# A change to a kernel

A Trainium2 kernel in raw Bass. Each change is traced through the code before it is run; then its result is given, and at the end why.

## The inputs

From the reference program:

~~~python
D_MODEL = 2048
BATCH = 1
SEQ = 256
DEPTH = 1
N_META = 16
SB_HEADS = 8
SB_HEAD_DIM = D_MODEL // 16
SB_WIDTH = SB_HEADS * SB_HEAD_DIM
POOL_WINDOWS = (2, 4, 8, 16)
POOL_GROUPS = len(POOL_WINDOWS)
POOL_WIDTH = D_MODEL // 2
POOL_GROUP_DIM = POOL_WIDTH // POOL_GROUPS
Q_BLOCK = 128
RMS_EPS = 1e-6
IN_SIZES = (SB_WIDTH, SB_WIDTH, SB_WIDTH, SB_WIDTH, POOL_WIDTH, POOL_WIDTH, D_MODEL, D_MODEL)
IN_COLS = sum(IN_SIZES)
CHUNK = 64
RET_HEADS = 8
RET_DK = D_MODEL // 16
RET_DV = D_MODEL // RET_HEADS
GDN_HEADS = 16
GDN_DK = D_MODEL // GDN_HEADS
GDN_DV = D_MODEL // GDN_HEADS
CONV_K = 4
XATTN_HEADS = 4
XATTN_DH = D_MODEL // XATTN_HEADS
MEM_TOKENS = 256
D_FF = 4 * D_MODEL
ROPE_THETA = 10000.0
NORM_EPS = 1e-6
GDN_QKV = 2 * GDN_HEADS * GDN_DK + GDN_HEADS * GDN_DV
IN_SPLITS = (RET_HEADS * RET_DK, RET_HEADS * RET_DK, RET_HEADS * RET_DV, RET_HEADS * RET_DV,
             GDN_QKV, GDN_HEADS, GDN_HEADS, GDN_HEADS * GDN_DV, D_MODEL, D_MODEL)
def setup_inputs(seed=0):
    out = dict(first_inputs(seed))
    for name, value in second_inputs(seed + 1).items():
        if name != "x":
            out[name + "_2"] = value
    return out
def setup_inputs(seed=0):
    import zlib
    import numpy as np
    out = dict(_drawn_inputs(seed))
    spreads = {}
    factors = {'norm_gain': 4.155,
     'norm_mix_g_2': 3.348,
     'ret_gn_g_2': 8.0,
     'gdn_norm_g_2': 8.0,
     'norm_x_g_2': 8.0,
     'norm_mem_g_2': 8.0,
     'norm_ffn_g_2': 13.912,
     'norm_final_g_2': 7.729}
    for name, (base, spread) in spreads.items():
        noise = np.random.default_rng([zlib.crc32(name.encode()), seed]).standard_normal(out[name].shape)
        drawn = base * np.exp(spread * noise) if base else spread * noise
        out[name] = jnp.asarray(drawn.astype(out[name].dtype))
    for name, factor in factors.items():
        out[name] = (out[name] * factor).astype(out[name].dtype)
    return out
~~~

## The kernel

This version passes the check below. Parts that the changes do not touch are left out, as marked.

~~~python
import numpy as np
import concourse.bass as bass
from concourse import mybir
ALU = mybir.AluOpType
ACT = mybir.ActivationFunctionType
F32 = mybir.dt.float32
F32R = mybir.dt.float32r
I32 = mybir.dt.int32
P = P_ = 128
D = 2048
NT = 16
T = 256
META = 16
L = T + META
UNIT = 2048
PI = float(np.pi)
def pairs():
    out = []
    def add(tag, i, src, c0, nu=2, r0=0, kt=8, nc=256):
        out.append((tag, i, src, r0, c0, nu, kt, nc))
# ... lines 21 to 24 left out
    for n, tag in enumerate("qkv"):
# ... lines 26 to 37 left out
    for h in range(4):
        add("rq", h, "w_in_2", 256 * h)
        add("rk", h, "w_in_2", 1024 + 256 * h)
        add("rv", h, "w_in_2", 2048 + 512 * h, nu=4, kt=4, nc=512)
        add("rg", h, "w_in_2", 4096 + 512 * h, nu=4, kt=4, nc=512)
        add("gta", h, "w_in_2", 14368 + 512 * h, nu=4, kt=4, nc=512)
    add("gab", 0, "w_in_2", 12288, nu=1, kt=16, nc=32)
    for h in range(8):
# ... lines 46 to 48 left out
        if h % 2 == 0:
            add("gz", h // 2, "w_in_2", 12320 + 512 * (h // 2), nu=4, kt=4, nc=512)
        else:
            add("gtb", h // 2, "w_in_2", 16416 + 512 * (h // 2), nu=4, kt=4, nc=512)
    for j in range(8):
        add("mk", j, "w_xkv_2", 256 * j)
    for j in range(4):
        add("mv", j, "w_xkv_2", 2048 + 512 * j, nu=4, kt=4, nc=512)
# ... lines 57 to 62 left out
    for b in range(8):
        for j in range(4):
            add("f1", (b, j), "w_ff1_2", 1024 * b + 256 * j)
        for j in range(4):
            add("f2", (b, j), "w_ff2_2", 512 * j, nu=2, r0=1024 * b, kt=4, nc=512)
# ... lines 68 to 78 left out
TURNS = {("u", 0), ("rq", 0), ("mk", 0), ("wo2", 0), ("xq", 0), ("xo", 0), ("f1", (0, 0))}
# ... lines 80 to 91 left out
def constants():
    c = np.zeros((P, NCON), np.float32)
    p = np.arange(P)[:, None]
    f = np.arange(P)[None, :]
    r, g, w = p % 64, f[:, 0:64], f[:, 0:32]
    tab = {
        "ident": p == f, "ones": np.ones((P, P)), "nones": -np.ones((P, P)), "ntri": -1.0 * (p >= f),
        "upto": p <= f, "beyond": p > f, "strict": g < r, "below": -1.0 * ((g == r) | ((r % 2 == 1) & (g == r - 1))),
        "eye": p % 64 == f[:, 0:64], "room": np.zeros((P, P)), "mhalf": np.full((P, 4), -0.5), "sgn": np.where(np.arange(P) < 64, -1.0, 1.0)[:, None],
        "invf": (1.0 / (np.float32(10000.0) ** (np.arange(0, 128, 2, dtype=np.float32) / np.float32(128))))[
            np.arange(P) % 64][:, None],
        "eps6": np.full((P, 1), 1e-6), "eps5": np.full((P, 1), 1e-5), "eps12": np.full((P, 1), 1e-12),
# ... lines 104 to 110 left out
    lg = np.log1p(-np.exp2(-5.0 - np.arange(8)))
    dec = np.zeros((P, 8, 384), np.float32)
    n = np.arange(256)
    for mt in range(2):
        m = mt * 128 + np.arange(128)
        w = np.exp(lg[None, :, None] * np.abs(n[None, None, :] - m[:, None, None]))
# ... lines 117 to 121 left out
    return c, dec.reshape(P, 8 * 384)
# ... lines 123 to 144 left out
RAW, SPL = 3, 3
COLS = [(0, 256, 0), (256, 400, 112), (400, 416, 240)]
def make_plan():
    P = Plan()
# ... lines 149 to 152 left out
    P.units, P.pairs = units, []
# ... lines 154 to 166 left out
    def lo_to(n):
        while done["lo"] < min(n, 2 * len(units)):
            j, k = divmod(done["lo"], 2)
# ... lines 170 to 183 left out
    def begin(kind, tag, ready):
        t, idx, src, r0, c0, nu, kt, nc = order[done["pair"]]
# ... lines 186 to 188 left out
        P.pairs.append({"kind": kind, "tag": tag, "idx": idx, "nu": nu, "kt": kt, "nc": nc, "bank": bank, "freed": freed, "ready": ready})
        return P.pairs[-1]
    def unit(half=False, hooks={}, lazy=False, first=None, last=None, ahead=False, late=False, handed=False):
        j = done["unit"]
        done["unit"] += 1
        lo_to(2 * (j + SPL - 1))
        hi_to(j + SPL)
# ... lines 196 to 200 left out
        if half:
            slot()
        if not handed:
            lo_to(2 * (j + SPL) - 1)
        add("mm", (j, 1))
        if first:
            first()
        if last and not late:
            last()
        if ahead:
            hi_to(j + 1 + SPL)
        slot()
        if last and late:
            old = list(tasks)
            last()
            for g in tasks[len(old):]:
                next(g)
        if not lazy:
            lo_to(2 * (j + SPL))
# ... lines 220 to 222 left out
    def pair(kind, tag, ready, evac, half=False, lazy=False, hooks={}, defer=False, ahead=False, late=False, handed=None):
        p = begin(kind, tag, ready)
        full = done["unit"] + p["nu"]
        def read():
            name, value = evac(tag, p["idx"], p["bank"], full)
            main.free(p["bank"], name, value)
        for k in range(p["nu"]):
            end = k == p["nu"] - 1
            unit(half, hooks, lazy and end, read_late if k == 0 else None, (lambda: waiting.append(read)) if end and defer else read if end else None, ahead, late, k == handed)
    def turns(kind, two, ready, half=False, hooks={}):
        ps = [(begin(kind, tag, ready), evac) for tag, evac in two]
        full = done["unit"] + 3
        def read(n):
            def f():
                p, evac = ps[n]
                name, value = evac(p["tag"], p["idx"], p["bank"], full + n)
                main.free(p["bank"], name, value)
            return f
        for k in range(4):
            unit(half, hooks, first=read_late if k == 0 else None, last=read(k - 2) if k > 1 else None)
    def evac(stage, idx, b, full, by="ev", **more):
        s = 0 if stage in ("u", "k", "v", "gab", "res", "rv", "rg", "gta", "gz", "gtb") else up("sum")
        return add(stage, idx, b=b, full=full, sum=s, ev=up(by), **more)
    def emptied(r):
        return ("sum", r["sum"]) if r["sum"] else ("ev", r["ev"])
    first, ready1 = [], [None] * NT
# ... lines 249 to 265 left out
    for pi in range(2):
        t, idx, src, _, c0, nu, kt, nc = order[pi]
        first.append(main.take()[0])
        P.pairs.append({"kind": "W", "tag": t, "idx": idx, "nu": nu, "kt": kt, "nc": nc, "bank": first[pi], "freed": None, "ready": phase1})
# ... lines 270 to 295 left out
    P.sum0 = up("nrm_vec")
# ... lines 297 to 301 left out
    add("ucopy", 0, b=first[0], full=3, c=up("ucopy"))
    main.free(first[0], "ucopy", 1)
# ... lines 304 to 307 left out
    def first_rows():
        evac("u", 0, first[0], 3, pool=up("pooled"))
    def second_read():
        name, value = emptied(evac("u", 1, first[1], 4, pool=up("pooled")))
        main.free(first[1], name, value)
# ... lines 313 to 403 left out
    P.pu_end = done["unit"]
# ... lines 405 to 428 left out
    P.layer1 = P.n["a_lo"]
    phase2 = ("a_lo", [at["a2", k // 2]["lo"] for k in range(NT)])
    late = []
    def nrm(name, k, first, twice=False):
        t, tf = tmp.take() if not first else (None, None)
        r = add("nrm", (name, k), t=t, tf=tf, x=P.xlast.get(k), sq=up("nrm_act", 2 if twice else 1), s=0 if first else up("nrm_vec"))
        if not first:
# ... lines 436 to 444 left out
    P.xlast = {}
    def ev_res(stage, names):
        def f(tag, idx, bs, full):
            j = idx[1] if isinstance(idx, tuple) else idx
            r = evac("res", (stage, idx), bs, full, j=j, before=P.xlast.get(j))
# ... lines 450 to 470 left out
    def early(stage, res, last, keys):
        def f():
            for k in keys:
                add(stage, k, used=last, res=res, hi=up("a_hi"), lo=up("a_lo"))
        return {(last, 0): f}
# ... lines 476 to 492 left out
    def second_half(stage, res, keys, then=None):
        keys, used = list(keys), done["unit"]
        def f(part):
            def g():
                for k in keys[part::2]:
                    add(stage, k, used=used, **res, hi=up("a_hi"), lo=up("a_lo"))
                if then and not part:
# ... lines 500 to 509 left out
        P.mixed = up("nrm_vec")
# ... lines 511 to 516 left out
        P.mix_ready = r["r"]
        yield
        finish("tok", "token")
        P.tok_ready = at["fin", "tok"]["r"]
# ... lines 521 to 527 left out
    P.xn = {}
# ... lines 529 to 535 left out
        for _ in range(4):
# ... lines 537 to 577 left out
    def g_ret(h):
# ... lines 579 to 587 left out
        b1, f1 = side.take()
        r = add("rav", h, b=(b0, b1), bf=(f0, f1), full=up("ret_pe"), v=up("ret_vec", 8), a=up("ret_act", 2))
# ... lines 590 to 609 left out
    for h in range(4):
        if h == 0:
            turns("T", (("rq", ev_rqk(0)), ("rk", ev_rqk(1))), phase3, half=True, hooks=hooks3)
# ... lines 613 to 624 left out
    pair("G", "gab", phase3, ev_gab, half=True)
    P.cacc, P.used = None, {}
# ... lines 627 to 661 left out
        P.cacc = ("cnv_pe", r["full"])
# ... lines 663 to 674 left out
    def g_gdn(h):
        b1, f1 = side.take()
        b2, f2 = side.take()
        r = add("g_dec", h, b1=b1, f1=f1, b2=b2, f2=f2, p1=up("gdn_pe"), p2=up("gdn_pe"), a1=up("gdn_vec"), a2=up("gdn_vec"),
# ... lines 679 to 696 left out
        for d in (2, 4, 8, 16, 32):
            b1, f1 = side.take()
            r = add("g_up", (h, d), x=x, b1=b1, f1=f1, p1=up("gdn_pe"), c=up("gdn_vec", 2), v=up("gdn_vec") if d == 4 else 0)
# ... lines 700 to 711 left out
            b2, f2 = side.take()
            r = add("g_down", (h, d), c=c, b2=b2, f2=f2, p2=up("gdn_pe"), xd=up("gdn_act", 2), n=up("gdn_vec", 2 if d < 32 else 1))
# ... lines 714 to 718 left out
        b1, f1 = side.take()
        r = add("g_up64", h, x=x, b1=b1, f1=f1, p1=up("gdn_pe"), c=up("gdn_vec"))
# ... lines 721 to 723 left out
        b2, f2 = side.take()
        r = add("g_down64", h, c=c, b2=b2, f2=f2, p2=up("gdn_pe"), x=up("gdn_vec"))
# ... lines 726 to 728 left out
        for t_ in range(2):
            b1, f1 = side.take()
            r = add("g_v", (h, t_), b=b1, bf=f1, p=up("gdn_pe"), v=up("gdn_vec"))
            side.free(b1, "gdn_vec", r["v"])
            yield
            b2, f2 = side.take()
            r = add("g_o", (h, t_), b=b2, bf=f2, p=up("gdn_pe"), y=0 if t_ else up("gdn_vec", 2), o=up("gdn_vec"))
# ... lines 736 to 748 left out
        b1, f1 = side.take()
        r = add("g_tr", h, b=b1, bf=f1, p=up("gdn_pe"), m=up("gdn_m"))
# ... lines 751 to 756 left out
    for h in range(8):
        pair("T", "dq", phase3, ev_conv(0), half=True, ahead=h > 0, late=h > 0)
        pair("T", "dk", phase3, ev_conv(1), half=True, ahead=h > 0, late=h > 0)
        pair("T", "dv", phase3, ev_conv(2), half=True, ahead=h > 0, late=h > 0, handed=0 if h else None)
        if h % 2 == 0:
            pair("N", "gz", phase3, ev_gz, half=True, ahead=h > 0)
# ... lines 763 to 777 left out
        def ev_gtb(tag, h_, bs, full):
            if h_ == 3:
                memn(range(4, 8), done["unit"])
            return ev_gtb_all(tag, h_, bs, full)
        pair("N", "gtb", phase3, ev_gtb, half=True, ahead=0 < h < 7, lazy=h == 7, hooks=first_mem if h == 7 else {})
# ... lines 783 to 791 left out
    turns("T", (("mk", ev_plain("mk")), ("mk", ev_plain("mk"))), phase4, half=True, hooks=hooks4)
    for j in range(2, 8):
        pair("T", "mk", phase4, ev_plain("mk"), half=True)
# ... lines 795 to 837 left out
    turns("T", (("xq", ev_xq), ("xq", ev_xq)), phase6, half=True, hooks=hooks6)
    for j in range(2, 8):
        pair("T", "xq", phase6, ev_xq, half=True, hooks=hooks_for(j == 7, "a6", None, range(4)))
    P.xq_end = done["unit"]
# ... lines 842 to 845 left out
    turns("T", (("xo", ev_xo), ("xo", ev_xo)), phase7, half=True)
    for j in range(2, 8):
        pair("T", "xo", phase7, ev_xo, half=True, lazy=j == 7, hooks=hooks_for(j == 7, "a7", "xo", range(8)))
    P.xo_end = done["unit"]
# ... lines 850 to 852 left out
    P.b_end = None
# ... lines 854 to 863 left out
    def ev_f2(tag, i, bs, full):
        r = add("f2", i, b=bs, full=full, ev=up("fadd", 2))
# ... lines 866 to 872 left out
    def ev_f1(tag, i, bs, full):
        t, tf = tmp.take()
        r = evac("f1", i, bs, full, t=t, tf=tf, a=up("f_act"), hi=up("b_hi"), lo=up("b_lo"), b_end=P.b_end)
# ... lines 876 to 880 left out
    for b in range(8):
        if b == 0:
            turns("T", (("f1", ev_f1), ("f1", ev_f1)), phase8, half=True, hooks=hooks8)
        for j in range(2 if b == 0 else 0, 4):
            pair("T", "f1", phase8, ev_f1)
        phase_b = ("b_lo", [at["f1", (b, k // 2)]["lo"] for k in range(8)])
        if b == 7:
            add("tables", 0)
        for j in range(4 if b < 7 else 3):
            rest = {(len(units) - 3, 0): all_weights} if (b, j) == (7, 2) else {}
            pair("N", "f2", phase_b, ev_f2, hooks=rest)
        P.b_end = done["unit"]
    last, u = begin("N", "f2", phase_b), done["unit"]
    P.split = (u, u + 1)
# ... lines 895 to 897 left out
        add("mm", (u + 1, m))
    def last_add(m):
        t, t2 = tmp.take(), tmp.take()
        x = add("f2m", m, b=last["bank"], x=up("fadd"))
        add("fsqm", m, t=t[0], tf=t[1], x=x["x"], s=up("fsq"))
        add("fxgm", m, t=t2[0], tf=t2[1], x=x["x"], g=up("fxg"))
        return t2[0]
    def last_factor(m):
        add("fin5", m, s=up("nrm_vec"), w=up("nrm_vec"), a=up("nrm_act", 2), r=up("nrm_vec", 3))
    def last_out(by, j, m, t=None):
        add("out", (j, m), by=by, t=t, v=up("out_" + by))
    def last_store(by, j, n, m):
        add("store", (j, n, m), by=by, v=P.n["out_" + by])
    last_sum(0)
    t0 = last_add(0)
    last_factor(0)
    last_sum(1)
    last_out("act", 0, 0)
    t1 = last_add(1)
    last_out("vec", 3, 0, t0)
    last_out("act", 1, 0)
    last_store("act", 0, 2, 0)
    last_out("vec", 2, 0)
    last_store("vec", 2, 2, 0)
    last_factor(1)
    last_out("vec", 3, 1, t1)
    last_store("vec", 3, 1, 1)
    last_out("act", 0, 1)
    last_store("act", 0, 1, 1)
    for j in (1, 2):
        last_out("vec", j, 1)
# ... lines 929 to 934 stand in the diff
    sems = {}
    def S(name):
        if name not in sems:
            sems[name] = nc.alloc_semaphore("s_" + name)
        return sems[name]
    base = (nc.sbuf_base + 63) // 64 * 64
    end = nc.sbuf_usable_end
    made = [0]
    def place(off, shape, dt=F32, name=None):
        made[0] += 1
        return nc.alloc_sbuf_tensor_at(name or f"t{made[0]}", shape, dt, offset=off)
    class Arena:
        def __init__(self, off):
            self.off = off
        def get(self, shape, dt=F32, name=None):
            n = 4
            for s in shape[1:]:
                n *= s
            o = self.off
            self.off = o + (n + 63) // 64 * 64
            assert self.off <= end, ("arena", shape, self.off - end)
# ... lines 956 to 963 stand in the diff
    AL = AA[:, :].rearrange("p (k s n) -> p k s n", s=2, n=L)
    AT = AA[:, 0:2 * NT * T].rearrange("p (k s n) -> p k s n", s=2, n=T)
    X = ar.get([P_, NT, T], F32, "X")
    con_off = ar.off
    con = ar.get([P_, NCON], F32, "con")
    vec = ar.get([P_, NVEC], F32, "vec")
    tmps, tmps_r = [], []
    for i in range(4):
        o = ar.off
        tmps.append(ar.get([P_, 512], F32, f"tmp{i}"))
        tmps_r.append(place(o, [P_, 512], F32R))
    ar.off += (A_off - ar.off) % 256
    boff = ar.off
    BB = ar.get([P_, 8, 2, T], F32R, "BB")
    q0 = ar.off
    qT = ar.get([P_, 8, T], name="qT")
    kT = ar.get([P_, 8 * L + 112], name="kT")
    v = ar.get([P_, 3, 1024], name="v")
    Macc_end = ar.off + 4 * NT * T
    Macc = ar.get([P_, NT, T], name="Macc")
    spb = [ar.get([P_, 416], name=f"sp{i}") for i in range(3)]
    ab = [ar.get([P_, 416], name=f"att{i}") for i in range(2)]
    r0 = ar.get([P_, L], name="r0")
    vst = place(Macc_end, [P_, 2 * L + 112], name="vst")
    ar = Arena(q0)
    hs = ar.get([P_, NT, L], name="hs")
    ub = [ar.get([P_, L], name=f"ub{i}") for i in range(2)]
    pa = [ar.get([P_, 2, L], name=f"pa{i}") for i in range(2)]
    pooled = ar.get([P_, 8, T], name="pooled")
    gpool = ar.get([P_, 8, T], name="gpool")
    poolw = ar.get([P_, 8, 256], name="poolw")
    ar = Arena(boff)
    acc0 = ar.get([P_, 2 * L], name="acc0")
    sq0 = [ar.get([P_, 2 * L], name=f"sq{i}") for i in range(2)]
    ar = Arena(boff)
# ... lines 999 to 1028 left out
    ar = Arena(ret_at)
# ... lines 1030 to 1038 left out
    ar = Arena(mark)
# ... lines 1040 to 1042 left out
        return ar.get(list(shape), name=name)
# ... lines 1044 to 1063 left out
    gz.append(ar.get([P_, 512], name="gz_1"))
# ... lines 1065 to 1071 left out
    vpc = [place(o, [P_, 2, 256], name=f"vpc{n}") for n, o in enumerate(vpos)]
    ar = Arena(rest_at)
# ... lines 1074 to 1079 left out
    ar = Arena(set1_at)
# ... lines 1081 to 1086 left out
    ar = Arena(vpos[0])
# ... lines 1088 to 1092 left out
    double = [nc.alloc_psum_tensor(f"double{i}", [P_, 1024], F32) for i in range(2)]
# ... lines 1094 to 1100 left out
    def two(x):
        return x.rearrange("p (a b) -> p a b", a=2)
    def flat(x):
        return x.rearrange("p a b -> p (a b)")
    def f2(x):
        return x[:, :, :].rearrange("p a b -> p (a b)")
    def four(x):
        return x.rearrange("p (a t) b -> p a t b", t=2)
    def bk(b):
        return bank[b][:, :].rearrange("p (a b) -> p a b", a=4)
    def bh(b):
        return bank[b][:, 0:256].rearrange("p (a b) -> p a b", a=4)
    def bc(name):
        return C(name).unsqueeze(1).broadcast_to([P_, 4, CON[name][1]])
    def by_block(x, d):
        return x.rearrange("p (b e) -> p b e", e=d)
    def odd(x, d):
        return x.rearrange("p (b two e) -> p b two e", two=2, e=d)[:, :, 1, :]
    def odds(x, d):
        return x.rearrange("p k (b two e) -> p k b two e", two=2, e=d)[:, :, :, 1, :]
    def col(x, h):
        return x[:, :, 2 * h:2 * h + 2].rearrange("p t h -> p h t").unsqueeze(3).broadcast_to([P_, 2, 2, 128])
    def X2(j):
        return flat(X[:, 2 * j:2 * j + 2, :])
    def half_of(j, k):
        w = units[j][2] * units[j][3] // 2
        return slice(k * w, (k + 1) * w)
    def A2(t, j):
        return AT[:, 2 * j:2 * j + 2, t, :]
    def XT2(j, m):
# ... lines 1131 to 1136 stand in the diff
        return whi[j % SPL][:, o:o + UNIT]
    def lo_of(j):
        o = set_off(j)[1]
        return wlo[j % SPL][:, o:o + UNIT]
    def halves(r):
        return [double[r["b"]][:, m * 512:(m + 1) * 512] for m in range(2)]
    rx = r0[:, META:L].unsqueeze(1).broadcast_to([P_, 2, T])
    c2 = cosb[:, :].unsqueeze(1).broadcast_to([P_, 2, T])
    s2 = sinb[:, :].unsqueeze(1).broadcast_to([P_, 2, T])
    SC = float(512 ** -0.5)
    HS = [k // 2 for k in range(8)] + [4] * 4 + [5] * 4
    HS_AT = [(0, 2), (2, 4), (4, 6), (6, 8), (8, 12), (12, 16)]
    TOKEN = {"mem": (fmem, "nm"), "tok": (ftok, "n2")}
    ROW = {"n1": rs1, "n3": rs, "n4": rs}
    RET_END = P.n["ret_m"]
    gdn_end = at["g_tr", 7]["m"]
    def tensor_program(q):
        asked = {}
        def free(f):
            if f:
                q.wait_ge(S(f[0]), f[1])
        def ones_sum(r, src, n):
            q.matmul(bank[r["b"]][:, 0:n], C("ones"), src, start=True, stop=True, skip_group_check=True).then_inc(S("nrm_pe"), 1)
        def mm_group(out, lhsT, rhs, start=True, stop=True):
            return q.matmul(out, lhsT, rhs, start=start, stop=stop, skip_group_check=True)
        def transpose(out, in_, ident=None):
            return q.transpose(out, in_, C("ident") if ident is None else ident)
        def operand(pr, a):
            if pr["ready"][0] == "b_lo":
                return BB[:, a, :, :]
            if pr["kind"] == "W":
                return AL[:, a, :, :]
# ... lines 1169 to 1174 stand in the diff
            pr = P.pairs[pi]
            kind, out = pr["kind"], double[pr["bank"]]
            if k == 0 and half == 0:
                free(pr["freed"])
            if j < 2:
                q.wait_ge(S("first_lo"), 2 * j + half + 1)
            else:
                q.wait_ge(S("w_lo"), 2 * j + half + 1)
            split = j in P.split
            if split:
                q.wait_ge(S("w_lo"), 2 * j + 2)
            wh = hi_of(j)[:, 0:kt * nc_].rearrange("p (t c) -> p t c", t=kt)
            wl = lo_of(j)[:, 0:kt * nc_].rearrange("p (t c) -> p t c", t=kt)
            for i in range(kt) if split else range(half * kt // 2, (half + 1) * kt // 2):
                a = k * kt + i
                name, ready = pr["ready"]
                if j < 2 and i % 4 == 2:
                    q.wait_ge(S("w_lo"), 2 * j + half + 1)
                if asked.get(name, 0) < ready[a]:
                    asked[name] = ready[a]
                    q.wait_ge(S(name), ready[a])
                both = operand(pr, a)
                hh, hl = both[:, 0, :], both[:, 1, :]
                first, last = k == 0 and i == 0, k == pr["nu"] - 1 and i == kt - 1
                for m in (half,) if split else range(1 if kind == "G" else 2):
                    cs = slice(m * 128, (m + 1) * 128)
                    if kind == "W":
                        o = out[:, m * 512:m * 512 + L]
                        mm_group(o, wh[:, i, cs], hh, start=first, stop=False)
# ... lines 1204 to 1213 stand in the diff
                        ins = mm_group(out[0:n, m * 512:m * 512 + T], wl[:, i, c], hh, start=False, stop=last)
            if split and k:
                ins.then_inc(S("last"), 1)
            elif half == 1:
                ins.then_inc(S("w_used"), 1)
        def s_r0s(_, r):
            free(r["bf"])
            q.wait_ge(S("ld_con"), 16)
            q.wait_ge(S("nrm_vec"), P.sum0)
            ones_sum(r, acc0[:, 0:L], L)
        def s_mix(g, r):
            free(r["bf"])
            q.wait_ge(S("ld_pw"), 16)
            q.wait_ge(S("pooled"), at["u", g]["pool"])
            for m in range(2):
                for k in range(2):
                    ins = mm_group(bank[r["b"]][:, m * T:(m + 1) * T], poolw[:, 2 * g + k, m * 128:(m + 1) * 128],
                                   pooled[:, 2 * g + k, :], start=m == 0 and k == 0, stop=k == 1)
            ins.then_inc(S("mix_pe"), 1)
        def s_vtr(h, r):
            free(r["bf"])
            q.wait_ge(S("pad"), 2)
            q.wait_ge(S("ev"), at["v", h // 2]["ev"])
            for k in range(3):
                o = h % 2 * L + k * 128
                ins = transpose(bank[r["b"]][:, k * 128:(k + 1) * 128], vst[:, o:o + 128])
            ins.then_inc(S("vtr_pe"), 1)
        def s_att_z(h, r):
            free(r["bf"])
            q.wait_ge(S("pad"), 1)
            q.wait_ge(S("ev"), at["k", min(h + 1, 7) // 2]["ev"])
            for k, (lo, hi, c) in enumerate(COLS):
                ins = mm_group(bank[r["b"]][:, lo:hi], kT[:, h * L + k * 128:h * L + (k + 1) * 128], qT[:, h, c:T], start=k == 0, stop=k == 2)
            ins.then_inc(S("att_pe"), 1)
        def s_att_e(h, r):
            q.wait_ge(S("att_pool"), at["att_z", h]["spc"])
            sp = spb[h % 3]
            for k, (lo, hi, c) in enumerate(COLS):
                for k2 in range(k, 3):
                    lo2, hi2, c2_ = COLS[k2]
                    ins = mm_group(bank[r["b"]][:, lo + c2_ - c:hi], C("ntri") if k2 == k else C("nones"), sp[:, lo2:hi2],
                                   start=False, stop=k2 == 2)
            ins.then_inc(S("att_pe"), 1)
        def s_att_o(h, r):
# ... lines 1258 to 1260 left out
            for k, (lo, hi, c) in enumerate(COLS):
                ins = mm_group(bank[r["b"]][:, c:T], v[:, k, h * 128:(h + 1) * 128], ab[h % 2][:, lo:hi], start=k == 0, stop=k == 2)
            ins.then_inc(S("att_pe"), 1)
        def s_fin(name, r):
# ... lines 1265 to 1268 left out
            else:
                src = TOKEN[name][1]
                q.wait_ge(S("nrm_vec"), P.mixed if name == "tok" else at["fold", src]["s"])
                for k in range(2):
                    ins = mm_group(bank[r["b"]][:, k:k + 1], acc[src][:, k * 128:(k + 1) * 128], C("ones")[:, 0:1])
# ... lines 1274 to 1284 left out
        def s_gab2(_, r):
            free(r["bf"])
            q.wait_ge(S("gab_vec"), at["gab1", 0]["v"])
            for k in range(2):
                mm_group(bank[r["b"]][:, k * 16:(k + 1) * 16], C("upto"), la[:, k, :])
            ins = mm_group(bank[r["b"]][:, 32:48], C("beyond"), la[:, 0, :])
            ins.then_inc(S("gab_pe"), 1)
        def s_rsc(key, r):
# ... lines 1293 to 1295 left out
            mm_group(bank[r["b"]][:, 0:256], rr[1][:, e, 0:128], rr[0][:, e, :])
            mm_group(bank[r["b"]][:, 256:384], rr[1][:, e, 128:256], rr[0][:, e, 128:256]).then_inc(S("ret_pe"), 1)
        def s_rav(h, r):
# ... lines 1299 to 1303 left out
            for e in range(2):
                b, cs = bank[r["b"][e]], slice(e * 256, (e + 1) * 256)
                mm_group(b[:, 0:256], ST[:, e, 0:128], V_[:, 0, cs])
                mm_group(b[:, 256:512], ST[:, e, 128:256], V_[:, 0, cs], start=True, stop=False)
                ins = mm_group(b[:, 256:512], ST[:, e, 256:384], V_[:, 1, cs], start=False, stop=True)
# ... lines 1309 to 1317 left out
        def s_cvn(key, r):
# ... lines 1319 to 1321 left out
            mm_group(bank[r["b"]][:, :], ones_r[:, :], cacc_r[:, :], start=True, stop=False)
            q.wait_ge(S("cnv_vec"), at["cvl", key]["lo"])
            mm_group(bank[r["b"]][:, :], ones_r[:, :], tmps_r[r["t"]][:, :], start=False, stop=True).then_inc(S("cnv_pe"), 1)
# ... lines 1325 to 1327 left out
        def s_g_dec(h, r):
            hd = [2 * h, 2 * h, 2 * h + 1, 2 * h + 1]
            k_ = qkv[1]
            free(r["f1"])
            q.wait_ge(S("gab_vec"), at["gab1", 0]["v"])
            for k in range(4):
                ins = mm_group(bank[r["b1"]][:, k * 128:(k + 1) * 128], la[:, k % 2, hd[k]:hd[k] + 1].broadcast_to([P_, 128]), C("upto"))
            ins.then_inc(S("gdn_pe"), 1)
            free(r["f2"])
            got("k", h)
            for k in range(4):
                ins = mm_group(bank[r["b2"]][:, k * 128:(k + 1) * 128], k_[:, k, :], k_[:, k, :])
            ins.then_inc(S("gdn_pe"), 1)
        def s_g_mat(h, r):
            free(r["f3"])
            got("q", h)
            for k in range(4):
                ins = mm_group(bank[r["b3"]][:, k * 128:(k + 1) * 128], qkv[1][:, k, :], qkv[0][:, k, :])
            ins.then_inc(S("gdn_pe"), 1)
        def s_g_x(h, r):
            free(r["bf"])
            for n, x in ((0, qkv[1]), (1, qkv[0])):
                for g in range(2):
                    ins = mm_group(bank[r["b"]][:, (2 * n + g) * 128:(2 * n + g + 1) * 128], qkv[1][:, 2 * g, :], x[:, 2 * g + 1, :])
            ins.then_inc(S("gdn_pe"), 1)
        def s_g_up(key, r):
            h, d = key
            free(r["f1"])
            q.wait_ge(S(r["x"][0]), r["x"][1])
            for k in range(4):
                ins = mm_group(by_block(bank[r["b1"]][EARLY, k * 64:(k + 1) * 64], d), Mc[h % 2][:, k, :], odd(TT_[h % 2][:, k, :], d))
            ins.then_inc(S("gdn_pe"), 1)
        def s_g_down(key, r):
            free(r["f2"])
            q.wait_ge(S("gdn_vec"), r["c"])
            for k in range(4):
                ins = mm_group(bank[r["b2"]][EARLY, k * 64:(k + 1) * 64], Td[:, k, :], Cm[:, k, :])
# ... lines 1365 to 1371 left out
        def s_g_up64(h, r):
            s = h % 2
            free(r["f1"])
            q.wait_ge(S(r["x"][0]), r["x"][1])
            for k in range(4):
                ins = mm_group(bank[r["b1"]][EARLY, k * 64:(k + 1) * 64], Mf[s][LATE, k, EARLY], TT_[s][LATE, k, LATE])
            ins.then_inc(S("gdn_pe"), 1)
        def s_g_down64(h, r):
            free(r["f2"])
            q.wait_ge(S("gdn_vec"), r["c"])
            for k in range(4):
                ins = mm_group(bank[r["b2"]][EARLY, k * 64:(k + 1) * 64], Td[EARLY, k, :], Ce[EARLY, k, :])
            ins.then_inc(S("gdn_pe"), 1)
        def s_g_v(key, r):
# ... lines 1386 to 1389 left out
            for g in range(2):
                ins = mm_group(bank[r["b"]][:, g * 128:(g + 1) * 128], TT_[h % 2][:, 2 * g + t_, :], vb[h % 2][:, 2 * g + t_, :])
            ins.then_inc(S("gdn_pe"), 1)
        def s_g_o(key, r):
# ... lines 1394 to 1397 left out
            if not t_:
                for g in range(2):
                    mm_group(b[:, 256 + g * 128:256 + (g + 1) * 128], cross[s][:, g, :], U[:, g, :])
            for g in range(2):
                o = b[:, g * 128:(g + 1) * 128]
                if t_:
                    mm_group(o, cross[s][:, 2 + g, :], U[:, g, :], start=True, stop=False)
                ins = mm_group(o, qkt[s][:, 2 * g + t_, :], U[:, 2 * t_ + g, :], start=not t_, stop=True)
# ... lines 1406 to 1417 left out
        def s_x_s(h, r):
# ... lines 1419 to 1421 left out
            for n in range(2):
                for k in range(4):
                    ins = mm_group(bank[r["b"]][:, n * T:(n + 1) * T], qx[h % 2][:, k, n * 128:(n + 1) * 128],
# ... lines 1425 to 1433 left out
        def s_x_o(key, r):
# ... lines 1435 to 1438 left out
            for e in range(2):
                k = 2 * d + e
                for mt in range(2):
                    ins = mm_group(bank[r["b"]][:, e * T:(e + 1) * T], vpc[2 * h + k // 2][:, mt, (k % 2) * 128:(k % 2 + 1) * 128],
# ... lines 1443 to 1457 left out
        for _ in range(6):
            mm_group(bank[2][:, 0:256], tmps[0][:, 0:128], tmps[0][:, 0:256])
        for stage, key in P.steps:
            if stage == "mm":
                mm(key)
            elif stage in own:
                own[stage](key, at[stage, key])
    def scalar_program(q):
# ... lines 1466 to 1468 left out
        def s_hi(key, r):
            j, k = key
            q.wait_ge(S(f"raw{j % RAW}"), 16 * (j // RAW + (1 if j % RAW == 2 else 0)))
            if j >= SPL:
                q.wait_ge(S("w_used"), j - SPL + 1)
            c = half_of(j, k)
            q.activation(hi_of(j)[:, c], raw[j % RAW][:, c], ACT.Copy).then_inc(S("w_hi"), 1)
        def s_hi0(key, r):
            j, n = key
            q.wait_ge(S(f"first{4 * j + n}"), 16)
            c = slice(512 * n, 512 * (n + 1))
            q.activation(hi_of(j)[:, c], raw[j][:, c], ACT.Copy).then_inc(S("w_hi" if n % 2 else "first_hi"), 1)
# ... lines 1481 to 1495 left out
        def s_sq0(j, r):
# ... lines 1497 to 1499 left out
            q.activation(dst[:, :], flat(hs[:, 2 * j:2 * j + 2, :]), ACT.Square).then_inc(S("nrm_act"), 1)
# ... lines 1501 to 1507 left out
        def s_gp(j, r):
            free(r["tf"])
            q.wait_ge(S("ev"), r["ev"])
            q.activation(tmps[r["t"]][:, :], flat(gpool[:, 2 * j:2 * j + 2, :]), ACT.Sigmoid).then_inc(S("sig"), 1)
# ... lines 1512 to 1549 left out
        def s_nrm(key, r):
            name, k = key
            free(r["tf"])
            if name == "nm":
                q.wait_ge(S("ld_mem"), 16)
                src = flat(Mm[:, 2 * k:2 * k + 2, :])
            else:
                q.wait_ge(S("ev"), r["x"])
                src = X2(k)
            if r["t"] is not None:
                dst = tmps[r["t"]]
            else:
# ... lines 1562 to 1564 left out
                elif name == "n3":
# ... lines 1566 to 1568 left out
            if name == "n2":
                for m in range(2):
                    q.activation(dst[:, m * T:(m + 1) * T], src[:, m * T:(m + 1) * T], ACT.Square,
                                 scale=V("final_gain", 2 * k + m)).then_inc(S("nrm_act"), 1)
            else:
                q.activation(dst[:, :], src, ACT.Square).then_inc(S("nrm_act"), 1)
# ... lines 1575 to 1640 left out
        def s_cvs(key, r):
# ... lines 1642 to 1644 left out
            q.activation(tmps[r["t"]][:, :], f2(cacc), ACT.Sigmoid).then_inc(S("cnv_act"), 1)
        def s_cvq(key, r):
            q.wait_ge(S("cnv_vec"), r["z"])
            s = tmps[r["t"]][:, :]
            q.activation(s, f2(qkv[key[1]]), ACT.Square).then_inc(S("cnv_act"), 1)
# ... lines 1650 to 1655 left out
        def s_g_dec(h, r):
# ... lines 1657 to 1660 left out
            q.activation(f2(dE), f2(dM), ACT.Exp).then_inc(S("gdn_act"), 1)
# ... lines 1662 to 1664 left out
        def s_g_down(key, r):
            h, d = key
            q.wait_ge(S("gdn_pe"), r["p2"])
            for n, x in enumerate(HALF):
# ... lines 1669 to 1710 left out
        def s_f1(i, r):
# ... lines 1712 to 1715 left out
            if r["b_end"] is not None:
# ... lines 1717 to 1747 left out
        own = {"xt": s_xt, "tables": s_tables, "fsq": s_fsq, "fsqm": s_fsqm, "fin5": s_fin5, "out": s_out, "store": s_store, "hi": s_hi, "hi0": s_hi0, "ucopy": s_ucopy, "load_vec": s_load_vec, "a1": s_a1, "sq0": s_sq0, "r0": s_r0, "gp": s_gp, "mix": s_mix, "att_z": s_att_z, "att_e": s_att_e,
# ... lines 1749 to 1754 left out
               "a6": s_a6, "f1": s_f1}
# ... lines 1756 to 1761 left out
    def vector_program(q):
# ... lines 1763 to 1777 left out
        def summed(out, r):
            both = double[r["b"]][:, :].rearrange("p (m x t) -> p m t x", m=2, x=2)
            q.reduce_sum(out, both, mybir.AxisListType.X).then_inc(S("sum"), 1)
            q.wait_ge(S("sum"), r["sum"])
        def s_lo(key, r):
# ... lines 1783 to 1785 left out
            tt(lo_of(j)[:, c], raw[j % RAW][:, c], hi_of(j)[:, c].bitcast(F32), ALU.subtract).then_inc(S("w_lo"), 1)
        def s_lo0(key, r):
# ... lines 1788 to 1790 left out
            tt(lo_of(j)[:, c], raw[j][:, c], hi_of(j)[:, c].bitcast(F32), ALU.subtract).then_inc(S("w_lo" if n % 2 else "first_lo"), 1)
# ... lines 1792 to 1815 left out
        def s_u(g, r):
# ... lines 1817 to 1826 left out
            src, n, k, lo = [ub[0], ub[1]], 1, 0, 0
            src = [x[:, :] for x in src]
            while n < 2 << g:
                lo += n
                for m in range(2):
                    ins = tt(pa[k % 2][:, m, lo:L], src[m][:, lo:L], src[m][:, lo - n:L - n], ALU.add)
# ... lines 1833 to 1835 left out
                src = [pa[k % 2][:, m, :] for m in range(2)]
                n, k = 2 * n, k + 1
            for m in range(2):
                ins = stt(pooled[:, 2 * g + m, :], src[m][:, META:L], 1.0 / (2 << g), ub[m][:, META:L], ALU.mult, ALU.subtract)
            ins.then_inc(S("pooled"), 1)
        def s_gp(j, r):
            full(r)
            g = flat(gpool[:, 2 * j:2 * j + 2, :])
# ... lines 1844 to 1901 left out
        def s_pu(j, r):
# ... lines 1903 to 1905 left out
            m = flat(Macc[:, 2 * j:2 * j + 2, :])
            tt(m, m, tmps[r["t"]][:, :], ALU.mult).then_inc(S("ev"), 1)
        def s_ga(j, r):
# ... lines 1909 to 1917 left out
            tt(x, x, flat(qT[:, 2 * j:2 * j + 2, :]), ALU.mult).then_inc(S("ga_x"), 1)
            b_lo(j, r)
        def s_au(j, r):
# ... lines 1921 to 1927 left out
            m = flat(Macc[:, 2 * j:2 * j + 2, :])
            tt(m, m, x, ALU.add).then_inc(S("merged"), 1)
        def split_low(src):
            def f(j, r):
                q.wait_ge(S("a_hi"), r["hi"])
                tt(A2(1, j), src(j), A2(0, j).bitcast(F32), ALU.subtract).then_inc(S("a_lo"), 1)
# ... lines 1934 to 1942 left out
        def s_res(key, r):
# ... lines 1944 to 1950 left out
            elif stage == "xo":
# ... lines 1952 to 1987 left out
        def s_trig(n, r):
            C1 = 6.28125
            C2 = float(np.float32(np.floor((2 * np.pi - C1) * 2 ** 20) / 2 ** 20))
            C3 = float(np.float32(2 * np.pi - C1 - C2))
# ... lines 1992 to 2005 left out
            elif n == 1:
                for i, c in enumerate((C1, C2, C3)):
# ... lines 2008 to 2020 left out
        def s_gab(_, r):
# ... lines 2022 to 2024 left out
            both = double[r["b"]][0:32, 0:2 * T].rearrange("p (x t) -> p t x", x=2)
            q.reduce_sum(tmps[r["t"]][0:32, 0:T], both, mybir.AxisListType.X).then_inc(S("gab_sum"), 1)
# ... lines 2027 to 2041 left out
        def ev_rqk(n):
            def f(h, r):
# ... lines 2044 to 2046 left out
                elif h >= 2:
# ... lines 2048 to 2062 left out
        def by_token(out, r):
            for m, x in enumerate(halves(r)):
                ins = ts1(out(m), x, ftok[:, m:m + 1], ALU.mult)
            ins.then_inc(S("ev"), 1)
        def gate_on(gate, last, stage):
            def f(h, r):
                if last:
                    q.wait_ge(S("gated"), at[last, h]["g"])
# ... lines 2071 to 2155 left out
        def s_cvv(h, r):
# ... lines 2157 to 2159 left out
            tt(f2(qkv[2]), f2(cacc), tmps[r["t"]][:, :], ALU.mult).then_inc(S("cnv_vec"), 1)
        def s_cvq(key, r):
# ... lines 2162 to 2165 left out
            tt(f2(qkv[n]), f2(cacc), tmps[r["t"]][:, :], ALU.mult).then_inc(S("cnv_vec"), 1)
# ... lines 2167 to 2169 left out
        def s_cvy(key, r):
            q.wait_ge(S("cnv_act"), at["cvn", key]["a"])
            x = f2(qkv[key[1]])
# ... lines 2173 to 2178 left out
        def s_g_dec(h, r):
# ... lines 2180 to 2185 left out
            stt(f2(dM), f2(dM), -1.0, f2(dM), ALU.mult, ALU.min).then_inc(S("gdn_vec"), 1)
# ... lines 2187 to 2220 left out
        def s_g_up(key, r):
# ... lines 2222 to 2224 left out
            for n, x in enumerate(HALF):
# ... lines 2226 to 2247 left out
        def s_g_v(key, r):
# ... lines 2249 to 2252 left out
            q.tensor_copy(flat(U[:, 2 * t_:2 * t_ + 2, :]), bank[r["b"]][:, 0:256]).then_inc(S("gdn_vec"), 1)
# ... lines 2254 to 2273 left out
        def s_g_tr(h, r):
            q.wait_ge(S("gdn_pe"), r["p"])
            m = flat(Macc2[:, 2 * h:2 * h + 2, :])
# ... lines 2277 to 2320 left out
        def s_x_t(h, r):
            q.wait_ge(S("xat_pe"), r["full"])
            q.tensor_copy(f2(pT), bank[r["b"]][:, :]).then_inc(S("xat_vec"), 1)
        def s_x_o(key, r):
# ... lines 2325 to 2328 left out
            q.tensor_copy(flat(Mx[:, 4 * h + 2 * d:4 * h + 2 * d + 2, :]), bank[r["b"]][:, :]).then_inc(S("xat_vec"), 1)
# ... lines 2330 to 2337 left out
        def s_f2(i, r):
            b, j = i
            if b:
                q.wait_ge(S("fadd"), at["f2", (b - 1, j)]["ev"])
# ... lines 2342 to 2351 left out
        def s_f2m(m, r):
            q.wait_ge(S("fadd"), at["f2", (6, 3)]["ev"])
            q.wait_ge(S("last"), m + 1)
# ... lines 2355 to 2373 left out
        def s_out(key, r):
            if r["by"] == "vec":
# ... lines 2376 to 2378 left out
                src = XT2(j, m) if j < 3 else tmps[r["t"]][:, :]
                ts1(XT2(j, m), src, rs5[:, m:m + 1], ALU.mult).then_inc(S("out_vec"), 1)
        own = {"lo": s_lo, "lo0": s_lo0, "a1": s_a1, "sq0": s_sq0, "fold0": s_fold0, "r0": s_r0, "u": s_u, "gp": s_gp, "mix": s_mix, "q": s_q,
# ... lines 2382 to 2394 left out
               "x_t": s_x_t, "x_o": s_x_o, "f1": s_f1, "f2": s_f2, "fxg": s_fxg, "f2m": s_f2m, "fxgm": s_fxgm, "fin5": s_fin5, "out": s_out}
# ... lines 2396 to 2398 left out
    def gpsimd_program(q):
# ... lines 2400 to 2407 left out
        for stage, key in P.steps:
# ... lines 2409 to 2413 left out
            elif stage == "pad_v":
                q.wait_ge(S("b_lo"), at["mix", 3]["lo"])
                q.memset(vst[:, 2 * L:2 * L + 112], 0.0).then_inc(S("pad"), 1)
            elif stage == "att_z":
                q.wait_ge(S("att_sp"), r["sp"])
                causal(spb[key % 3])
            elif stage == "att_e":
                q.wait_ge(S("att_act"), r["a"])
                causal(ab[key % 2])
            elif stage == "begin2":
                q.wait_ge(S("a_lo"), P.layer1)
                q.dma_start(pi32[:, :], A["pos"]).then_inc(S("ld_pos"), 16)
                q.dma_start(f2(dec), A["dec"]).then_inc(S("ld_dec"), 16)
                q.dma_start(Mm[:, :, :], A["memT"]).then_inc(S("ld_mem"), 16)
            elif stage == "rshift":
# ... lines 2429 to 2431 left out
                x, y = f2(rqk[h % 2][n]), tmps[r["t"]]
# ... lines 2433 to 2436 left out
            elif stage == "g_nrm":
# ... lines 2438 to 2443 left out
            elif stage == "g_clear":
                q.wait_ge(S("gdn_pe"), at["g_v", (key, 1)]["p"])
                q.memset(TT_[key % 2][EARLY, :, LATE], 0.0).then_inc(S("cleared"), 1)
            elif stage == "begin_gdn":
# ... lines 2448 to 2451 left out
    def sync_program(q):
        def s_load(j, r):
# ... lines 2454 to 2456 left out
            q.dma_start(raw[j % RAW][:, 0:w], A["wall"][j, :, 0:w]).then_inc(S(f"raw{j % RAW}"), 16)
        def s_load0(key, r):
            j, n = key
            c = slice(512 * n, 512 * (n + 1))
            q.dma_start(raw[j][:, c], A["wall"][j, :, c]).then_inc(S(f"first{4 * j + n}"), 16)
# ... lines 2462 to 2469 left out
        def s_load_mb(n, r):
# ... lines 2471 to 2474 left out
            q.dma_start(mblk[n][:, :], flat(A["memT"][:, 2 * n:2 * n + 2, :])).then_inc(S(f"mb{n}"), 16)
# ... lines 2476 to 2485 left out
        own = {"load": s_load, "load0": s_load0, "load_hs": s_load_hs, "load_con": s_load_con, "load_rest": s_load_rest, "load_mb": s_load_mb, "load_fg": s_load_fg, "store": s_store}
        for stage, key in P.steps:
            if stage in own:
                own[stage](key, at.get((stage, key)))
        q.wait_ge(S("stored"), 16 * 6)
    with nc.Block() as block:
        @block.tensor
        def _(q):
            tensor_program(q)
        @block.scalar
        def _(q):
            scalar_program(q)
        @block.vector
        def _(q):
            vector_program(q)
        @block.gpsimd
        def _(q):
            gpsimd_program(q)
        @block.sync
        def _(q):
            sync_program(q)
def feature_major(a):
    n, d = a.shape
    return np.ascontiguousarray(a.reshape(n, d // P, P).transpose(2, 1, 0))
def columns(a):
    return a.reshape(-1, P).T
def layout(inputs):
    g = {k: np.asarray(v) for k, v in inputs.items()}
    order = pairs()
    wall = np.zeros((sum(p[5] for p in order), P, UNIT), np.float32)
# ... lines 2516 to 2522 stand in the diff
        vec[:, o:o + m] = v
    for name in ("norm_gain", "final_gain", "norm_mix_g_2", "norm_x_g_2", "norm_mem_g_2", "norm_ffn_g_2", "norm_final_g_2",
                 "pool_scale", "ret_gn_g_2", "gdn_norm_g_2"):
        put(name, columns(g[name].reshape(-1)))
    put("conv_w_2", g["conv_w_2"][0].reshape(4, 48, P).transpose(2, 1, 0).reshape(P, 192))
    put("dt", np.broadcast_to(g["gdn_dt_bias_2"][0], (P, 16)))
    put("alog", np.broadcast_to(g["gdn_a_log_2"][0], (P, 16)))
    con, dec = constants()
    return {
        "wall": wall, "vec": vec, "con": con, "dec": dec,
        "xT": feature_major(g["x"][0]), "hsT": feature_major(np.concatenate([g["meta_tokens"], g["x"][0]], axis=0)), "memT": feature_major(g["mem_2"][0]),
        "fgain": np.ascontiguousarray(np.broadcast_to(g["norm_final_g_2"].reshape(-1), (P, D))),
        "poolw": np.ascontiguousarray(g["pool_w"][0].reshape(8, P, 256).transpose(1, 0, 2)),
        "pos": np.ascontiguousarray(np.broadcast_to(g["positions_2"][0].astype(np.int32), (P, T))),
    }
def kernel(**inputs):
    import concourse.bacc as bacc
    from concourse.bass_utils import run_bass_kernel_spmd as run
    nc = bacc.Bacc("TRN2", target_bir_lowering=False, num_devices=1)
    arrays = layout(inputs)
    A = {k: nc.dram_tensor(f"in_{k}", a.shape, mybir.dt.from_np(a.dtype), kind="ExternalInput").ap() for k, a in arrays.items()}
    A["out"] = nc.dram_tensor("out_0", (P, 2, D), F32, kind="ExternalOutput").ap()
    program(nc, A)
    r = run(nc, [{f"in_{k}": a for k, a in arrays.items()}], core_ids=[0])
    got = r.results[0]["out_0"]
    return np.ascontiguousarray(got.transpose(1, 0, 2).reshape(1, T, D))
~~~

## The check

Each version is built for the chip and then run in the instruction-level simulator with its race detector on. The run must end, and the outputs must be finite and agree with the reference within bounds. A version can fail by a data race, a semaphore race, a deadlock, NaN or inf, wrong values, a read of memory that it has not written, or a refusal by the build. The simulator fills memory that was never written with NaN and refuses most reads of bytes that still belong to an earlier tile.

## Change 1, to the kernel above

~~~diff
--- before.py
+++ after.py
@@ -929,6 +929,25 @@
         last_store("vec", j, 1, 1)
     assert done["unit"] == len(units) and done["pair"] == len(order) and not tasks
     return P
+NONE = (None, (0, 0))
+PLAIN = (None, None, None, (0, 16))
+FEATURE_WAYS = {
+    (0, 1): (None, (4, 8), None, (0, 16)), (0, 2): ((4, 8), None, None, (0, 16)), (0, 3): ((4, 8), (4, 8), None, (0, 16)),
+    (1, 0): ((4, 8), (4, 16), None, (0, 16)), (1, 1): ((4, 8), (2, 8), None, (0, 16)), (1, 2): ((4, 8), (8, 8), None, (0, 16)), (1, 3): ((4, 8), (4, 4), None, (0, 16)),
+    (2, 0): ((4, 8), (8, 4), None, (0, 16)), (2, 1): ((4, 8), (16, 8), None, (0, 16)), (2, 2): (None, (4, 16), None, (0, 16)), (2, 3): (None, (2, 8), None, (0, 16)),
+    (3, 0): (None, (8, 8), None, (0, 16)), (3, 1): ((16, 8), None, None, (0, 16)), (3, 2): ((2, 8), (4, 8), None, (0, 16)), (3, 3): ((4, 4), (4, 8), None, (0, 16)),
+    (4, 0): ((8, 4), (4, 8), None, (0, 16)), (4, 1): ((16, 4), (4, 8), None, (0, 16)), (4, 2): ((32, 4), (4, 8), None, (0, 16)), (4, 3): ((32, 8), (4, 8), None, (0, 16)),
+    (5, 0): ((4, 8), (4, 8), None, (0, 0)), (5, 1): ((4, 8), (4, 8), None, (0, 32)), (5, 2): ((4, 8), (4, 8), None, (0, 48)), (5, 3): ((4, 8), (4, 8), None, (16, 16)),
+    (6, 0): ((4, 8), (4, 8), None, (32, 32)), (6, 1): ((4, 8), (4, 8), None, (8, 8)), (6, 2): (None, None, None, (8, 24)), (6, 3): ((4, 8), (4, 16), None, (32, 48)),
+    (7, 0): (None, None, (4, 8), (0, 16)), (7, 1): ((4, 8), (4, 8), (4, 8), (0, 16)), (7, 2): ((4, 8), (4, 8), (2, 16), (0, 16)), (7, 3): (None, None, (4, 16), (0, 16)),
+}
+TOKEN_WAYS = {}
+for n, way in enumerate(((None, (0, 0)), ((4, 8), (0, 0)), ((4, 8), (16, 0)), ((4, 8), (32, 0)), ((4, 8), (24, 0)), ((4, 8), (0, 16)), ((4, 8), (0, 32)),
+                         ((4, 8), (0, 48)), ((4, 8), (16, 16)), ((4, 8), (32, 32)), ((4, 8), (24, 24)), ((4, 8), (8, 8)), ((4, 8), (8, 24)), ((4, 8), (4, 4)),
+                         (None, (16, 16)), (None, (32, 32)), (None, (0, 32)), (None, (8, 8)), ((4, 4), (0, 0)), ((8, 4), (0, 0)), ((16, 4), (0, 0)),
+                         ((32, 4), (0, 0)), ((64, 4), (0, 0)), ((32, 8), (0, 0)), ((2, 2), (0, 0)), ((16, 8), (16, 16)), ((2, 8), (16, 16)), ((8, 8), (16, 16)),
+                         ((4, 16), (16, 16)), ((2, 16), (8, 8)), ((4, 8), (2, 2)), ((4, 8), (0, 0)))):
+    TOKEN_WAYS[divmod(n, 4)] = way
 def program(nc, A):
     P = make_plan()
     at, units = P.at, P.units
@@ -956,8 +975,8 @@
             return place(o, shape, dt, name)
     ar = Arena(base)
     raw = [ar.get([P_, UNIT], F32, f"raw{i}") for i in range(RAW)]
-    whi = [ar.get([P_, UNIT + 0], F32R, f"whi{i}") for i in range(SPL)]
-    wlo = [ar.get([P_, UNIT + 64], F32R, f"wlo{i}") for i in range(SPL)]
+    whi = [ar.get([P_, UNIT + 32], F32R, f"whi{i}") for i in range(SPL)]
+    wlo = [ar.get([P_, UNIT + 48], F32R, f"wlo{i}") for i in range(SPL)]
     ar.off += (base - ar.off) % 256
     A_off = ar.off
     AA = ar.get([P_, 2 * NT * L], F32R, "AA")
@@ -1131,6 +1150,10 @@
         return XT[:, m, 512 * j:512 * (j + 1)]
     def set_off(j):
         pr = P.pairs[units[j][0]]
+        if pr["tag"] == "f2":
+            return TOKEN_WAYS.get(pr["idx"], NONE)[1]
+        if pr["tag"] == "f1":
+            return FEATURE_WAYS.get(pr["idx"], PLAIN)[3]
         return (0, 16 if pr["kind"] == "T" else 0)
     def hi_of(j):
         o = set_off(j)[0]
@@ -1169,6 +1192,8 @@
             if pr["tag"] in ("gp", "q", "mp", "ga", "ma"):
                 return AL[:, a, :, META:L]
             return AT[:, a, :, :]
+        def walk(way, x):
+            return x if way is None else x.rearrange("p (b s r) -> p s b r", s=way[0], r=way[1])
         def mm(key):
             j, half = key
             pi, k, kt, nc_ = units[j]
@@ -1204,10 +1229,16 @@
                         mm_group(o, wh[:, i, cs], hl, start=False, stop=False)
                         ins = mm_group(o, wl[:, i, cs], hh, start=False, stop=last)
                     elif kind == "N":
-                        o = out[:, m * 512:(m + 1) * 512]
-                        mm_group(o, hh[:, cs], wh[:, i, :], start=first, stop=False)
-                        mm_group(o, hh[:, cs], wl[:, i, :], start=False, stop=False)
-                        ins = mm_group(o, hl[:, cs], wh[:, i, :], start=False, stop=last)
+                        way = TOKEN_WAYS.get(pr["idx"], NONE)[0] if pr["tag"] == "f2" else None
+                        o, h_, l_ = walk(way, out[:, m * 512:(m + 1) * 512]), walk(way, wh[:, i, :]), walk(way, wl[:, i, :])
+                        mm_group(o, hh[:, cs], h_, start=first, stop=False)
+                        mm_group(o, hh[:, cs], l_, start=False, stop=False)
+                        ins = mm_group(o, hl[:, cs], h_, start=False, stop=last)
+                    elif pr["tag"] == "f1":
+                        long, short, rows, _ = FEATURE_WAYS.get(pr["idx"], PLAIN)
+                        o, s_ = out[:, m * 512:(m + 1) * 512], out[:, m * 512:m * 512 + T]
+                        mm_group(walk(long, o), walk(rows, wh[:, i, cs]), walk(long, flat(both)), start=first, stop=False)
+                        ins = mm_group(walk(short, s_), walk(rows, wl[:, i, cs]), walk(short, hh), start=False, stop=last)
                     else:
                         n, c = (nc_, slice(0, nc_)) if kind == "G" else (128, cs)
                         mm_group(out[0:n, m * 512:m * 512 + 2 * T], wh[:, i, c], both, start=first, stop=False)
@@ -2516,7 +2547,12 @@
     for n, (pi, k) in enumerate(unit_order(order)):
         tag, idx, src, r0, c0, nu, kt, ncol = order[pi]
         r = r0 + k * kt * P
-        wall[n, :, 0:kt * ncol] = g[src][0][r:r + kt * P, c0:c0 + ncol].reshape(kt, P, ncol).transpose(1, 0, 2).reshape(P, kt * ncol)
+        part = g[src][0][r:r + kt * P, c0:c0 + ncol]
+        rows = FEATURE_WAYS.get(idx, PLAIN)[2] if tag == "f1" else None
+        if rows is not None:
+            order_ = np.arange(P).reshape(-1, rows[0], rows[1]).transpose(1, 0, 2).reshape(-1)
+            part = part[:, np.concatenate([m * P + np.argsort(order_) for m in range(ncol // P)])]
+        wall[n, :, 0:kt * ncol] = part.reshape(kt, P, ncol).transpose(1, 0, 2).reshape(P, kt * ncol)
     vec = np.zeros((P, NVEC), np.float32)
     def put(name, v):
         o, m = VEC[name]
~~~

### Trace

1. The diff, hunk by hunk.
 - New tables NONE, PLAIN, FEATURE_WAYS (keyed (b, j)) and TOKEN_WAYS (32 entries through `divmod(n, 4)`).
 - `whi` grows from UNIT+0 to UNIT+32 columns, and `wlo` shrinks from UNIT+64 to UNIT+48, three buffers each.
 - `set_off` gives f1 and f2 units their own start offsets.
 - `walk` is a new view helper.
 - `mm`: kind N passes output and moving operand through `walk`. A new f1 branch walks output, moving and stationary operands.
 - `layout` permutes the weight columns for f1 pairs that have `rows`.
 No semaphore, bank choice or plan step changes.

2. Are the tables complete and their keys right? The TOKEN_WAYS rows hold 7, 7, 7, 7 and 4 entries, 32 in all, so the keys run (0,0) to (7,3). The plan adds f1 and f2 with idx `(b, j)`, and `begin` stores `"idx": idx` and `"tag": tag`. FEATURE_WAYS lacks only (0,0), which takes PLAIN: offsets (0,16), as every T pair had before. The last pair (7,3) of f2 is made by `begin("N","f2", phase_b)` and gets `((4,8),(0,0))`. Every lookup resolves.

3. Do the offsets stay inside the buffers? `hi_of` slices `[o:o+UNIT]`. The largest hi offset is 32, in f1 (6,0) and (6,3) and in several f2 pairs: 32+2048 = 2080, exactly the width of `whi`. The largest lo offset is 48, in f1 (5,2), (6,3) and f2 (1,3): 2096, exactly the width of `wlo`. Non-f units need at most 16. The smallest nonzero offset is 2 floats, 8 bytes, a multiple of the 4-byte element, which is what the Trainium skill's SBUF page asks of an operand start. In bounds with nothing to spare.

4. Space. Old: 3·8192 (raw) + 3·8192 + 3·8448 = 74496, a multiple of 256. New: 24576 + 3·8320 + 3·8384 = 74688, padded by `(base - ar.off) % 256` to 74752. `A_off` moves up 256 bytes. The later alignment is taken relative to `A_off`, so everything behind it shifts by the same 256.
 The long arena after that: AA 34816, X 16384, tmps 8192, BB 16384, qT 8192, kT 9152, v 12288, Macc 16384, sp 4992, att 3328, r0 1088. With 74752 this makes 205952, plus `con`, `vec` and up to 255 bytes of alignment. NCON and NVEC are in left-out lines; the visible names suggest about 5.9 KB, near 211.8 KB against 212992 (208 KiB), before `nc.sbuf_base`. The margin is small, but the total cannot be formed: the deciding widths and the other arenas are left out. A residual risk of a refusal remains.

5. Do different offsets in one slot open a race? Take unit j in slot j % 3. `s_hi` waits `w_used >= j - SPL + 1`, which means unit j-3 is finished, since `w_used` rises on the last matmul of half 1. The skill's tensor page has matmuls complete in program order, so this covers all reads of the old unit, wherever its offset lay. `s_lo` reads `hi_of(j)`, so it needs the `w_hi` increment of that half, which came after the same wait. The lines that hold the `s_lo` waits are left out, but their counts are by unit and half, not by address. Half 0 and half 1 of one unit share one offset, so the halves stay disjoint. For the split units `ins.then_inc(S("last"), 1)` stays as it was, and no later unit reuses their slots.

6. Does every writer and reader of one unit agree on the offset? `s_hi`, `s_hi0`, `s_lo`, `s_lo0` and `mm` all go through `hi_of(j)` and `lo_of(j)`, which call `set_off(j)` from the fixed `P.pairs`. Units 0 and 1 are of kind W and keep (0,0). No byte is read that its own unit has not written, since `kt * nc_` = 2048 for f1 (8·256) and f2 (4·512).

7. Kind N with a walk. For (4,8) on 512 columns b = 16; the view visits s outermost (step 8), then b (step 32), then r (step 1). The n-th streamed column of `wh` and the n-th output column have the same index, so each product lands where it did before. The extreme (64,4) has s·r = 256 and b = 2; (2,2) has b = 128. All products 4, 16, 32, 64, 128 and 256 divide 512. The three matmuls of a group share `way`, and each covers all 512 columns of one bank. `start=first` clears the bits of that bank only. Half m = 1 uses the next bank.

8. The f1 branch. Its operand is `AT[:, a, :, :]`, two contiguous rows of 256, so `flat(both)` is 512 contiguous values [hi | lo]. The first matmul goes to `out[:, m*512:(m+1)*512]`, the old `m * 512 + 2 * T`. The second puts wl·hh on the first 256 columns, as before. `long` may be (32,8), product 256, dividing 512. `short` is at most (16,8), product 128, dividing 256. `long` and `short` may differ within a group: does this break accumulation? The bits and sums belong to PSUM columns, and each walk visits every column once, so no. `summed` still reads the columns in plain order.

9. Stationary permutation. For rows (4,8), `order_[t]` is the memory column visited at step t of the walk. The host writes `part[:, argsort(order_)]`, so memory column q holds the original column inv[q], and step t reads inv[order_[t]] = t. The walk undoes the host permutation. (2,16) has b = 4 and (4,16) has b = 2, both fitting 128. `ncol // P` = 2 blocks match `cs` for m = 0 and 1. `wl` derives elementwise from the same raw, so it has the same order, and it uses `walk(rows, ...)` too. Pair (7,0) has long and short None but rows set, and both matmuls apply it.

10. Legality. Each walked operand is a partition dim plus three element dims, and the partition step is untouched. The skill describes operands as 4-D step/count patterns, with later dims stepping inside a partition. Output widths are 512 or 256 fp32, inside one bank. Strided PSUM and SBUF walks cost speed only. The skill does not say whether a float32r operand has a stricter rule on innermost runs; the shortest run here is 2, with even starts.

11. Weighing. No ordering changed, and the permutations cancel exactly. The riskiest new access is the stationary walk over host-permuted columns, closed by `np.argsort(order_)` against `walk(rows, ...)`. Next are the exact-fit offsets 32 and 48, closed by UNIT+32 and UNIT+48. What is left is the 256 extra bytes or an unseen operand rule, either of which would be a refusal. The forecast is a pass.

Verdict before the run: it passes the check (chance of passing: 84 in 100).

### Result

The version was refused by the build.

~~~text
AssertionError: matmul: the stationary operand (lhsT) lowers to [[2080, 128], [8, 4], [32, 4], [1, 8]], which must be a [K, M] pattern with exactly one free dimension (got 4 dims including the partition dim); slice or rearrange lhsT so its free dims merge (the compiler back end: "RHS AP can only have one free dimension")
  line 2525, in _: tensor_program(q)
  line 1493, in tensor_program: mm(key)
  line 1240, in mm: mm_group(walk(long, o), walk(rows, wh[:, i, cs]), walk(long, flat(both)), start=first, stop=False)
  line 1184, in mm_group: return q.matmul(out, lhsT, rhs, start=start, stop=stop, skip_group_check=True)
~~~

## Trying a fix

The message refuses the stationary operand in the f1 branch: [2080, 128] is the `whi` row of UNIT + 32 columns, and [8, 4], [32, 4], [1, 8] are what `walk(rows, wh[:, i, cs])` makes of 128 columns with rows (4, 8): s, b and r, three free dims where one is allowed. Rows are set only for f1 pairs (7, 0) to (7, 3), so the first to reach it is (7, 0), whose own long and short are None. The wl matmul has the same walk. The (2, 16) and (4, 16) rows have the same slip, since their dims do not merge either. A repair needs a stationary walk of one step that the host order still cancels. Dropping only the walk would leave permuted weights. Taking every second of the 256 columns, starting at m, is one free dim of 128, and it keeps a host-permuted stationary operand in both matmuls.

~~~diff
--- before.py
+++ after.py
@@ -940,5 +940,5 @@
     (5, 0): ((4, 8), (4, 8), None, (0, 0)), (5, 1): ((4, 8), (4, 8), None, (0, 32)), (5, 2): ((4, 8), (4, 8), None, (0, 48)), (5, 3): ((4, 8), (4, 8), None, (16, 16)),
     (6, 0): ((4, 8), (4, 8), None, (32, 32)), (6, 1): ((4, 8), (4, 8), None, (8, 8)), (6, 2): (None, None, None, (8, 24)), (6, 3): ((4, 8), (4, 16), None, (32, 48)),
-    (7, 0): (None, None, (4, 8), (0, 16)), (7, 1): ((4, 8), (4, 8), (4, 8), (0, 16)), (7, 2): ((4, 8), (4, 8), (2, 16), (0, 16)), (7, 3): (None, None, (4, 16), (0, 16)),
+    (7, 0): (None, None, 2, (0, 16)), (7, 1): ((4, 8), (4, 8), 2, (0, 16)), (7, 2): ((4, 8), (4, 8), 2, (0, 16)), (7, 3): (None, None, 2, (0, 16)),
 }
 TOKEN_WAYS = {}
@@ -1195,4 +1195,6 @@
         def walk(way, x):
             return x if way is None else x.rearrange("p (b s r) -> p s b r", s=way[0], r=way[1])
+        def stepped(rows, x, m):
+            return x[:, m * 128:(m + 1) * 128] if rows is None else x.rearrange("p (c m) -> p m c", m=rows)[:, m, :]
         def mm(key):
             j, half = key
@@ -1238,6 +1240,6 @@
                         long, short, rows, _ = FEATURE_WAYS.get(pr["idx"], PLAIN)
                         o, s_ = out[:, m * 512:(m + 1) * 512], out[:, m * 512:m * 512 + T]
-                        mm_group(walk(long, o), walk(rows, wh[:, i, cs]), walk(long, flat(both)), start=first, stop=False)
-                        ins = mm_group(walk(short, s_), walk(rows, wl[:, i, cs]), walk(short, hh), start=False, stop=last)
+                        mm_group(walk(long, o), stepped(rows, wh[:, i, :], m), walk(long, flat(both)), start=first, stop=False)
+                        ins = mm_group(walk(short, s_), stepped(rows, wl[:, i, :], m), walk(short, hh), start=False, stop=last)
                     else:
                         n, c = (nc_, slice(0, nc_)) if kind == "G" else (128, cs)
@@ -2551,6 +2553,5 @@
         rows = FEATURE_WAYS.get(idx, PLAIN)[2] if tag == "f1" else None
         if rows is not None:
-            order_ = np.arange(P).reshape(-1, rows[0], rows[1]).transpose(1, 0, 2).reshape(-1)
-            part = part[:, np.concatenate([m * P + np.argsort(order_) for m in range(ncol // P)])]
+            part = part[:, np.arange(ncol).reshape(rows, ncol // rows).T.reshape(-1)]
         wall[n, :, 0:kt * ncol] = part.reshape(kt, P, ncol).transpose(1, 0, 2).reshape(P, kt * ncol)
     vec = np.zeros((P, NVEC), np.float32)
~~~

The stationary pattern becomes [2, 128], one free dim. The host puts original column m * 128 + t at 2 * t + m, and step t of block m reads exactly that column, so values are unchanged for both wh and wl. Each read stays within its own i and half, so the waits still cover it. Allocation had gone through, and all earlier f1 and f2 walks had been accepted at their matmul calls. What remains is a float32r rule on a stationary step of 2, or a fault that only the run shows. Chance of passing: 87 in 100.

The patched version passed the check.

The run confirms that the build takes a stationary step of 2 on float32r weights and that the outputs agree with the reference (the patched version was not run on a chip). The patch cures the fault for the check. It gives up part of the change: the three block shapes `(4, 8)`, `(2, 16)` and `(4, 16)` become one step. The walks on outputs and moving operands stay. No other printed stationary operand goes through `walk`.

## Why change 1 failed

The build states the deciding rule itself: a matmul's stationary operand is `[K, M]`, one partition dim and exactly one free dim. The output and the moving operand may keep several; the walked ones before pair (7, 0) were built. Before the change `wh[:, i, cs]` and `wl[:, i, cs]` took 128 adjacent columns, which is one step and one count, so the rule was met.

On a chip. The build refuses this version, so no program exists and nothing reaches a chip.

The trace in hindsight. Step 10 went wrong. It recorded "Each walked operand is a partition dim plus three element dims" and passed that for every operand from the general description of four step/count pairs. It never separated the stationary operand from the moving one and the output. Its doubt went to the length of innermost runs, which plays no part.

The TensorE page of the Trainium skill speaks of a column step for the weights, a single number, when it gives the limits of Fast Weight Load. That was a cue to ask whether three steps are allowed.

Step 9 is right that the values cancel, yet that says nothing about legality. Step 11 named this access the riskiest and closed its values; it kept "an unseen operand rule" only as a remaining risk and did not tie it to this operand. Step 4 left a space refusal open; the patched version keeps the same buffer widths and passes, so space was not the fault.

To carry over. When a change rearranges matmul operands, write out the free dims of `lhsT` separately: outside the FP8 DoubleRow modes they must merge into one step and count, even where the moving operand and output may keep several.
